# A change to a kernel

A Trainium2 kernel in Tile. Each change is traced through the code before it is run; then its result is given, and at the end why.

## The inputs

From the reference program:

~~~python
D_MODEL = 1024
BATCH = 1
SEQ = 1024
DEPTH = 1
DEC_BATCH = 1
DEC_SEQ = 64
PAST_LEN = 512
CHUNK = 64
Q_BLOCK = 128
D_MIX = D_MODEL
D_ATTN = D_MIX // 2
D_SSM = D_MIX - D_ATTN
N_HEADS = 8
QK_NOPE = 64
QK_ROPE = 32
V_DIM = D_ATTN // N_HEADS
KV_LORA = 256
Q_LORA = 768
ROPE_THETA = 10000.0
SSM_GROUP = 16
N_SSM_GROUPS = D_SSM // SSM_GROUP
SSM_STATE = 64
D_FF = 4 * D_MODEL
D_IN = Q_LORA + KV_LORA + QK_ROPE + D_SSM
SPLITS = (Q_LORA, Q_LORA + KV_LORA, Q_LORA + KV_LORA + QK_ROPE)
SOFTMAX_SCALE = (QK_NOPE + QK_ROPE) ** -0.5
EPS = 1e-6
NEG_INF = -1e30
kernel_name = "hybrid_mla_s5_streaming_step"
_first_inputs = setup_inputs
_narrow_inputs = setup_inputs
~~~

The reference program's inputs, by name, type and shape:

~~~text
x_prompt: float32 [1, 1024, 1024]
x_sample: float32 [1, 64, 1024]
cache_kv_latent: float32 [1, 1, 512, 256]
cache_k_rope: float32 [1, 1, 512, 32]
state_ssm_re: float32 [1, 1, 32, 64]
state_ssm_im: float32 [1, 1, 32, 64]
g_mix: float32 [1, 1024]
w_in: float32 [1, 1024, 1568]
g_q_a: float32 [1, 768]
w_q_up: float32 [1, 768, 768]
g_kv_a: float32 [1, 256]
w_kv_up: float32 [1, 256, 1024]
a_re: float32 [1, 32, 64]
a_im: float32 [1, 32, 64]
log_step: float32 [1, 32]
b_re: float32 [1, 32, 64, 16]
b_im: float32 [1, 32, 64, 16]
c_re: float32 [1, 32, 16, 64]
c_im: float32 [1, 32, 16, 64]
d_skip: float32 [1, 512]
w_glu: float32 [1, 512, 512]
g_attn_out: float32 [1, 512]
g_ssm_out: float32 [1, 512]
w_out: float32 [1, 1024, 1024]
g_mlp: float32 [1, 1024]
w_up: float32 [1, 1024, 4096]
w_down: float32 [1, 4096, 1024]
g_final: float32 [1024]
~~~

## The kernel

This version passes the check below. Parts that the changes do not touch are left out, as marked.

~~~python
import math
from contextlib import ExitStack
import numpy as np
import concourse.bass as bass
import concourse.tile as tile
from concourse import mybir
from concourse._compat import with_exitstack
F32 = mybir.dt.float32
F32R = mybir.dt.float32r
I32 = mybir.dt.int32
AF = mybir.ActivationFunctionType
ALU = mybir.AluOpType
PSUM = bass.MemoryType.PSUM
NT = 1088
# ... lines 15 to 17 left out
CH = [(0, 384), (384, 384), (768, 320)]
EPS = 1e-6
# ... lines 20 to 23 left out
def tile_hybrid_step(ctx: ExitStack, tc: tile.TileContext, I: dict, O: dict):
    nc = tc.nc
    act, dve, pool, pe = nc.scalar, nc.vector, nc.gpsimd, nc.tensor
    const = ctx.enter_context(tc.tile_pool(name="const", bufs=1))
    pages = ctx.enter_context(tc.tile_pool(name="pages", bufs=NPAGE))
    pp_ = ExitStack()
    psum = pp_.enter_context(tc.tile_pool(name="psum", bufs=4, space=PSUM))
    def pg(shape, name, dt=F32):
        return pages.tile(shape, dt, tag="pg", name=name)
    ps1 = psum
    def psb(name):
        return ps1.tile([128, 512], F32, tag="b", name=name)
    def psa(name):
        return ps1.tile([128, 2, 512], F32, tag="a", name=name, bufs=2)
    def lo_sub(eng, out, src, hi):
        eng.tensor_tensor(out, src, hi, op=ALU.subtract)
    def f(ap):
        return ap.bitcast(F32)
    ident = const.tile([128, 128], F32, name="ident")
# ... lines 43 to 45 left out
    g_at, g_ss, g_ml, g_fi = gains[:, 16:20], gains[:, 20:24], gains[:, 24:32], gains[:, 32:40]
# ... lines 47 to 49 left out
    act.activation(hpi, ones, AF.Copy, scale=math.pi / 2)
# ... lines 51 to 55 left out
    def tok_tiles(c0, n):
        return [(i, min(128, NT - 128 * i)) for i in range(c0 // 128, (c0 + n + 127) // 128)]
    def col_sums(ps, sq, c0, n, base=0):
        for i, m in tok_tiles(c0, n):
            pe.matmul(ps[:m, i:i + 1], lhsT=sq[:, 128 * i - base:128 * i - base + m], rhs=ones, start=True, stop=True)
    def rsqrt_col(out, ps, dim, tmp, pre=None, eps=EPS):
        v, t = tmp
        if pre is None:
            dve.tensor_scalar(v, ps, 1.0 / dim, eps, op0=ALU.mult, op1=ALU.add)
        else:
            dve.scalar_tensor_tensor(v, ps, 1.0 / dim, pre, op0=ALU.mult, op1=ALU.mult)
            dve.tensor_scalar(v, v, EPS, None, op0=ALU.add)
        act.activation(out, v, AF.Sqrt)
        dve.reciprocal(out, out)
        dve.tensor_tensor(t, out, out, op=ALU.mult)
        dve.scalar_tensor_tensor(t, t, -0.5, v, op0=ALU.mult, op1=ALU.mult)
        dve.scalar_tensor_tensor(out, t, 1.5, out, op0=ALU.add, op1=ALU.mult)
    def rows_from(dst, col, c0, n, name):
        ps = psb(name)
        for i, m in tok_tiles(c0, n):
            pe.transpose(ps[:, 128 * i - c0:128 * i - c0 + m], col[:m, i:i + 1].to_broadcast([m, 128]), ident[:m, :m])
        act.copy(dst, ps[:, :n])
# ... lines 78 to 88 left out
    ph1t = pt_.enter_context(tc.tile_pool(name="ph1t", bufs=1))
# ... lines 90 to 104 left out
    def mm_u(half, ps, i, kt):
        if i < 8:
            lh = xh[kt // 2][:, kt % 2, 128 * i:128 * i + 128]
            ll = xl[kt // 2][:, kt % 2, 128 * i:128 * i + 128]
        else:
            lh, ll = xsh[:, kt], xsl[:, kt]
        w = wu_pg[half][kt // 4]
        rh, rl = w[:, 0, kt % 4], w[:, 1, kt % 4]
# ... lines 113 to 117 left out
        wr = st([128, 4, 272], f"wur{half}{k}")
# ... lines 119 to 128 left out
        c0 = 16 * half
# ... lines 130 to 152 left out
    def cq_evac(mt, ci, ps):
        c0, n = CH[ci]
# ... lines 155 to 157 left out
        else:
            s_ = ph1t.tile([128, 384], F32, name=f"sqq{mt}_{ci}", tag="sqt", bufs=2)
            act.activation(s_[:, :n], ps[:, :n], AF.Square)
            pool.tensor_tensor(sq_q[:, c0:c0 + n], sq_q[:, c0:c0 + n], s_[:, :n], op=ALU.add)
    def mm_x1(ps, w, c0, n, kt):
        lh, ll = w[0][:, 128 * kt:128 * kt + 128], w[1][:, 128 * kt:128 * kt + 128]
        rh, rl = xh[kt // 2][:, kt % 2, c0:c0 + n], xl[kt // 2][:, kt % 2, c0:c0 + n]
# ... lines 165 to 175 left out
    def square(kt):
# ... lines 177 to 179 left out
        else:
            sq = st([128, NT], f"sq{kt}")
# ... lines 182 to 184 left out
    for kt in range(8):
# ... lines 186 to 205 left out
        act.activation(xhk, xr, AF.Copy, scale=g_mix[:, kt:kt + 1])
# ... lines 207 to 211 left out
        for ci, (c0, n) in enumerate(CH):
# ... lines 213 to 221 left out
    for ci in [2, 0, 1]:
# ... lines 223 to 233 left out
    for q, c in ((slice(0, 128), slice(0, 8)), (slice(0, 64), slice(8, 9)), (slice(0, 128), slice(9, 10))):
        rsqrt_col(rcol[q, c], psx[q, c], 1024, [t[q, c] for t in ctmp])
    pool.tensor_tensor(xsr, xsr, g_mix[:, :, None].to_broadcast([128, 8, 128]), op=ALU.mult)
    act.copy(xsh, xsr)
    lo_sub(dve, xsl, xsr, f(xsh))
# ... lines 239 to 249 left out
    for i in range(NF, 9):
# ... lines 251 to 253 left out
        ps = psb(f"pu{i}")
        for kt in range(8):
# ... lines 256 to 258 left out
    nc.sync.dma_start(sp, I["ssm"][:, 0:608])
    spb = raw1([128, 512], "spb")
    nc.sync.dma_start(spb, I["ssm"][:, 608:1120])
# ... lines 262 to 266 left out
    nc.sync.dma_start(iot, I["iot"])
# ... lines 268 to 279 left out
    def stt(out, a, s, b, o1, o2):
        dve.scalar_tensor_tensor(out, a, s, b, op0=o1, op1=o2)
    def exp_small(y):
# ... lines 283 to 287 left out
        stt(r, n, -0.693359375, yc, ALU.mult, ALU.add)
        stt(r, n, 2.12194440e-4, r, ALU.mult, ALU.add)
        dve.tensor_scalar(q, r, 1.0 / 5040, None, op0=ALU.mult)
        for k in (720, 120, 24, 6, 2, 1):
            stt(q, q, 1.0 / k, r, ALU.add, ALU.mult)
# ... lines 293 to 295 left out
        stt(e2, q, 1.0, ei.bitcast(F32), ALU.add, ALU.mult)
        return e2
    def round_(out, a, scale=None):
        if scale is None:
            ts2(out, a, MAGIC, MAGIC, ALU.add, ALU.subtract)
        else:
            ts2(out, a, scale, MAGIC, ALU.mult, ALU.add)
            dve.tensor_scalar(out, out, MAGIC, None, op0=ALU.subtract)
    dt = exp_small(ls)
    y_ = small()
    tt(y_, ar, dt, ALU.mult)
    mag = exp_small(y_)
# ... lines 308 to 313 left out
    stt(rr, kk, -C1, ang, ALU.mult, ALU.add)
    stt(rr, kk, -C2, rr, ALU.mult, ALU.add)
    stt(rr, kk, -C3, rr, ALU.mult, ALU.add)
# ... lines 317 to 320 left out
    act.activation(cs, ab, AF.Sin, bias=hpi, scale=-1.0)
# ... lines 322 to 360 left out
    dve.reciprocal(den, den)
# ... lines 362 to 371 left out
    cfr_b = cfr[:, :, None].to_broadcast([128, 16, 16])
    cfi_b = cfi[:, :, None].to_broadcast([128, 16, 16])
# ... lines 374 to 385 left out
    def ssm_pair(p):
# ... lines 387 to 389 left out
        for table, n, (xr_, xi_), raw, ra, rb in (
                (pwr, 4, (Bb[:, 0, p], Bb[:, 1, p]), Wr, slice(0, 2), slice(1, 3)),
                (pw, 5, (c_re[:, p], c_im[:, p]), Hr, slice(0, 3, 2), slice(1, 4, 2))):
            for k, x, rows in ((0, xr_, ra), (2, xi_, rb)):
                pool.tensor_tensor(pr[:, k:k + 2, :n], x[:, None, None, :].to_broadcast([128, 2, n, 16]),
                                   table[:, rows, p][:, :, :, None].to_broadcast([128, 2, n, 16]), op=ALU.mult)
            for g in range(2):
                q = slice(64 * g, 64 * g + 64)
                pool.tensor_tensor(raw[q, :, :, 16 * g:16 * g + 16], pr[q, 0:2, :n], pr[q, 2:4, :n], op=ALU.subtract)
        yield
        pk = psb(f"pk{p}")
        for r in range(2):
            pe.transpose(pk[:, 128 * r:128 * r + 128], Wr[:, r].rearrange("p t c -> p (t c)"), ident)
# ... lines 403 to 412 left out
        lo_sub(dve, Wl, pk[:, 0:256], f(Wh))
        kk = par[:32, 1600:1856].rearrange("p (r c) -> p r c", r=2)
        act.copy(kk[:, 0], pk[:32, 256:384])
        lo_sub(dve, kk[:, 1], pk[:32, 256:384], f(kk[:, 0]))
# ... lines 417 to 419 left out
        lo_sub(pool, Hl.rearrange("p (r c) -> p r c", r=2), Hr[:, :, 1:5].rearrange("p r l c -> p r (l c)"),
               f(Hh).rearrange("p (r c) -> p r c", r=2))
        act.copy(Uh, Up)
        lo_sub(pool if '2' in AB else dve, Ul, Up, f(Uh))
# ... lines 424 to 426 left out
        act.activation(rt, iot, AF.Identity, scale=0.0, bias=rho[:, p:p + 1])
        act.activation(rt[:, 256:257], iot[:, 0:1], AF.Copy, scale=0.0)
# ... lines 429 to 432 left out
        act.activation(tA, iot, AF.Copy, scale=fhp)
        act.activation(tB, iot, AF.Copy, scale=fhp, bias=MAGIC)
        stt(tA, tB, MAGIC, tA, ALU.subtract, ALU.subtract)
        stt(tA, iot, nfl[:, p:p + 1], tA, ALU.mult, ALU.add)
        act.activation(tB, tA, AF.Copy, bias=MAGIC)
        stt(tA, tB, MAGIC, tA, ALU.subtract, ALU.subtract)
        act.activation(tab[:, 0], tA, AF.Sin, scale=6.2831850)
        act.activation(tab[:, 1], tA, AF.Sin, scale=-6.2831850)
        act.activation(tB, tA, AF.Abs)
        act.activation(tab[:, 2], tB, AF.Sin, bias=hpi, scale=-6.2831850)
        yield
        V = psa(f"V{p}")
# ... lines 445 to 451 left out
        sin_c, cos_c = tab[:, 0:2, 1:], tab[:, 2, 1:][:, None, :].to_broadcast([128, 2, 271])
# ... lines 453 to 457 left out
        act.activation(A[:, :, 0], iot[:, 0:2], AF.Copy, scale=0.0)
# ... lines 459 to 467 left out
        lo_sub(pool if '3' in AB else dve, Sl, A, f(Sh))
        yield
        Y = psb(f"Y{p}")
# ... lines 471 to 474 left out
        for j, (lh, rh) in enumerate(ops):
            pe.matmul(Y[:, 0:272], lhsT=lh, rhs=rh, start=(j == 0), stop=(j == len(ops) - 1))
        stt(Up, Up, dsk[:, p:p + 1], Y[:, 0:272], ALU.mult, ALU.add)
# ... lines 478 to 481 left out
    def ssm_done(n):
        return ssm_next[0] >= n and not any(p < n for p, _ in ssm_live)
    def tick(n=1):
        for _ in range(n):
# ... lines 486 to 490 left out
            for group in (ssm_live, others):
                for g in list(group):
                    try:
                        next(g[1])
# ... lines 495 to 500 left out
    def stats_q():
        psq = psb("psq")
        col_sums(psq, sq_q, 0, NT)
        dve.tensor_tensor(rx2, rcol, rcol, op=ALU.mult)
        for q, c in ((slice(0, 128), slice(0, 8)), (slice(0, 64), slice(8, 9))):
            rsqrt_col(rc2[q, c], psq[q, c], 768, [t[q, c] for t in ctmp], rx2[q, c])
            dve.tensor_tensor(rc2[q, c], rc2[q, c], rcol[q, c], op=ALU.mult)
        for out, s_ in ((qsc, SCALE), (qsn, -SCALE)):
            dve.tensor_scalar(out, rc2[:, 0:9], s_, None, op0=ALU.mult)
# ... lines 510 to 513 left out
    w_nxt = load_split(I["w_a"][3], 1024, "wa1")
    for i in range(9):
        ps = psb(f"pv{i}")
        for kt in range(8):
# ... lines 518 to 524 left out
    def split_cq(kt):
# ... lines 526 to 530 left out
        lo_sub(pool if str(kt) in '5' else dve, cql[kt // 2][:, kt % 2], src, f(cqh[kt // 2][:, kt % 2]))
    latr = [None, None]
    for mt in range(1, 8):
        w_cur = w_nxt
        if mt < 7:
            w_nxt = load_split(I["w_a"][(mt + 3) % 8], 1024, f"wa{mt + 1}")
        else:
            w_nxt = load_split(I["w_q"][0], 768, "wq0")
# ... lines 539 to 547 left out
        if mt < 7:
            for ci, (c0, n) in enumerate(CH):
                ps = psb(f"pq{mt}_{ci}")
# ... lines 551 to 557 left out
        else:
            pt = [psb(f"pq{mt}_{ci}") for ci in range(3)]
            for kt in range(8):
                for ci, (c0, n) in enumerate(CH):
                    mm_x1(pt[ci], w_cur, c0, n, kt)
            for ci, (c0, n) in enumerate(CH):
                act.copy(latr[1][:, c0:c0 + n], pt[ci][:, :n])
                tick(T1)
    for kt in range(6):
        if not (SPM and kt < 2):
            split_cq(kt)
    def mm_q(ps, w, c0, n, kt):
        lh, ll = w[0][:, 128 * kt:128 * kt + 128], w[1][:, 128 * kt:128 * kt + 128]
        rh, rl = cqh[kt // 2][:, kt % 2, c0:c0 + n], cql[kt // 2][:, kt % 2, c0:c0 + n]
        pe.matmul(ps[:, :n], lhsT=lh, rhs=rh, start=(kt == 0), stop=False)
        pe.matmul(ps[:, :n], lhsT=lh, rhs=rl, start=False, stop=False)
        pe.matmul(ps[:, :n], lhsT=ll, rhs=rh, start=False, stop=(kt == 5))
    def stats_kv():
        pskv = psb("pskv")
        for ci, (c0, n) in enumerate(CH):
            s2 = ph1t.tile([128, 384], F32, name=f"s2{ci}", tag="sqt", bufs=2)
            s3 = ph1t.tile([128, 384], F32, name=f"s3{ci}", tag="sqt", bufs=2)
            act.activation(s2[:, :n], latr[0][:, c0:c0 + n], AF.Square)
            act.activation(s3[:, :n], latr[1][:, c0:c0 + n], AF.Square)
            pool.tensor_tensor(s2[:, :n], s2[:, :n], s3[:, :n], op=ALU.add)
            col_sums(pskv, s2, c0, n, c0)
        for q, c in ((slice(0, 128), slice(0, 8)), (slice(0, 64), slice(8, 9))):
            rsqrt_col(rc3[q, c], pskv[q, c], 256, [t[q, c] for t in ctmp], rx2[q, c])
            dve.tensor_tensor(rc3[q, c], rc3[q, c], rcol[q, c], op=ALU.mult)
    def latent(ci):
        c0, n = CH[ci]
        skv = ph1t.tile([128, 384], F32, name=f"skv{ci}", tag="sqt", bufs=2)
        rows_from(skv[:, :n], rc3, c0, n, f"pskvr{ci}")
        for mt in range(2):
            z = latr[mt][:, c0:c0 + n]
            stt(z, z, g_kv[:, mt:mt + 1], skv[:, :n], ALU.mult, ALU.mult)
            nc.sync.dma_start(O["lat"][:, mt, c0:c0 + n], z)
            act.copy(lat_h[:, mt, c0:c0 + n], z)
            lo_sub(pool, lat_l[:, mt, c0:c0 + n], z, f(lat_h[:, mt, c0:c0 + n]))
# ... lines 597 to 605 left out
    yT = [None, None]
    YO = [8, 0, 1, 2, 3, 4, 5, 6, 7]
    def y_out(j):
        yT[j] = pg([128, 2, NT], f"yT{j}")
        for i in YO:
            yk = ph1t.tile([128, 8, 32], F32, name=f"yk{j}_{i}", tag="sqt", bufs=2)
# ... lines 612 to 619 left out
            pt = psb(f"pyt{j}_{i}")
            for k in range(2):
                pe.transpose(pt[:, 128 * k:128 * k + 128],
                             yk.rearrange("p q c -> p (q c)")[:, 128 * k:128 * k + 128], ident)
            yield
            if i < 8:
                act.activation(yT[j][:, :, 128 * i:128 * i + 128], pt[:, 0:256].rearrange("p (k c) -> p k c", k=2),
                               AF.Gelu_apprx_tanh)
            else:
                for k in range(2):
                    act.activation(yT[j][:, k, 1024:1088].rearrange("p (t c) -> p t c", c=16),
# ... lines 631 to 634 left out
    for mt in range(6):
# ... lines 636 to 638 left out
        if mt < 5:
            w_nxt = load_split(I["w_q"][mt + 1], 768, f"wq{mt + 1}")
        else:
            w_nxt = load_split(I["w_k"], 1024, "wk_")
        if mt == 0:
            pt = [psb(f"pqn{mt}_{ci}") for ci in range(3)]
            for kt in range(6):
                for ci, (c0, n) in enumerate(CH):
# ... lines 647 to 650 left out
        if mt in (0, 2):
# ... lines 652 to 655 left out
        for ci, (c0, n) in enumerate(CH):
            if mt == 0:
                ps = pt[ci]
            else:
                ps = psb(f"pqn{mt}_{ci}")
# ... lines 661 to 669 left out
    def rotate():
        for c0, n in CH[::-1]:
            c = slice(c0, c0 + n)
            ca, ta = (st([128, 2, 384], f"{x}{c0}")[:, :, :n] for x in ("ca", "ta"))
            nc.sync.dma_start(ca, I["qcs"][:, :, c])
            yield
            pool.tensor_tensor(ta, ca, rot[0][:, c][:, None, :].to_broadcast([128, 2, n]), op=ALU.mult)
            dve.tensor_tensor(ca, ca, rot[1][:, c][:, None, :].to_broadcast([128, 2, n]), op=ALU.mult)
# ... lines 678 to 687 left out
            lo_sub(pool, qrl[:, :, c0:c0 + m], ta[:, :, 0:m], f(qrh[:, :, c0:c0 + m]))
    def rotated_sample(ta):
        ps = psb("pqr1")
        for j in range(2):
            pe.transpose(ps[:64, 128 * j:128 * j + 128], ta[:, j], ident)
# ... lines 693 to 697 left out
        ps = psb("pqr2")
        for h in range(8):
            pe.transpose(ps[:32, 64 * h:64 * h + 64], X[:, 32 * h:32 * h + 32], ident[:64, :64])
        act.copy(QK[0:32, 576:1088], ps[:32])
        act.copy(QK[64:96, 576:1088], ps[:32])
        lo_sub(dve, QK[32:64, 576:1088], ps[:32], f(QK[0:32, 576:1088]))
# ... lines 704 to 708 left out
    wvh, wvl = load_split(I["w_v"], 1024, "wv_")
    vn = ph1.tile([64, 4, 2, 128], F32R, name="vn")
    clr = raw1([128, 2, 512], "clr")
    nc.sync.dma_start(clr, I["cl"])
    def mm_kv(o, ops, k):
        (lh, ll), (rh, rl) = ops
        pe.matmul(o, lhsT=lh, rhs=rh, start=(k == 0), stop=False)
        pe.matmul(o, lhsT=lh, rhs=rl, start=False, stop=False)
        pe.matmul(o, lhsT=ll, rhs=rh, start=False, stop=(k == 1))
    def w_kv(kt, mt):
        col = 256 * mt + 128 * kt
        return wkh[:, col:col + 128], wkl[:, col:col + 128]
# ... lines 721 to 724 left out
    lo_sub(pool, cl[:, 1], clr, f(cl[:, 0]))
    kc = [pg([128, 4, 512], f"kc{r}", F32R) for r in range(2)]
    for mt in range(4):
        ps = psb(f"pkc{mt}")
        for kt in range(2):
            mm_kv(ps, (w_kv(kt, mt), (cl[:, 0, kt], cl[:, 1, kt])), kt)
        act.copy(kc[0][:, mt], ps)
        lo_sub(dve, kc[1][:, mt], ps, f(kc[0][:, mt]))
# ... lines 733 to 738 left out
    l4r = pw[:, 0, :, 4][:, :, None].to_broadcast([128, 16, 2])
    l4i = pw[:, 1, :, 4][:, :, None].to_broadcast([128, 16, 2])
# ... lines 741 to 756 left out
    nc.sync.dma_start(mraw, I["mrow"])
    act.copy(mrow, mraw)
    def rope_keys():
        for z in (kT_h, kT_l):
            pool.memset(f(z[0:32, 1]), 0.0)
        for g in range(2):
            pkr = psb(f"pkr{g}")
            for i in range(4):
                pe.transpose(pkr[:32, 128 * i:128 * i + 128], kr[:, 4 * g + i], ident)
            yield
            for r0, b in ((64, 0), (32, 1)):
                o = slice(512 * g, 512 * g + 512)
                act.copy(kT_h[r0:r0 + 32, b, o], pkr[:32])
                lo_sub(dve, kT_l[r0:r0 + 32, b, o], pkr[:32], f(kT_h[r0:r0 + 32, b, o]))
            yield
    kp, vp = [None, None], [None, None]
    def keys(mt, ci):
        c0, n = CH[ci]
        ps = psb(f"pk_{mt}_{c0}")
        for kt in range(2):
# ... lines 777 to 779 left out
        if n > m:
            act.copy(kn[0][:, mt], ps[:, m:n])
            lo_sub(dve, kn[1][:, mt], ps[:, m:n], f(kn[0][:, mt]))
    def values_new(i):
        ps = psb(f"pv{i}")
        m = 64 if i == 8 else 128
        for kt in range(2):
            c = slice(128 * i, 128 * i + m)
# ... lines 788 to 793 left out
    def split_v(v, ps):
        z = ps.rearrange("p (k c) -> p k c", k=4)
        act.copy(v[:, :, 0], z)
        lo_sub(dve, v[:, :, 1], z, f(v[:, :, 0]))
# ... lines 798 to 804 left out
    for mt in range(4):
# ... lines 806 to 814 left out
    def head_rows(h):
        if h % 2 == 0:
            return slice(0, 64), 64, slice(0, 96)
        return slice(64, 128), 32, slice(0, 128)
    def load_v(src, nj, name, h, rows=128, dst=None, j0=0):
        if VHP and rows == 128 and nj == 8:
            (pool if VHP == 1 else dve).tensor_copy(dst[:rows, j0:j0 + nj, 0:64], src)
        else:
            act.copy(dst[:rows, j0:j0 + nj, 0:64], src)
        lo_sub(pool, dst[:rows, j0:j0 + nj, 64:128], src, f(dst[:rows, j0:j0 + nj, 0:64]))
    staged = {}
    NMP = 0; STP = 1; VHP = 2
    def stage(mt):
        out = []
        for src, x in ((qn, "q"), (kp, "k")):
# ... lines 830 to 835 left out
            lo_sub(dve if STP == 3 and mt > 0 else pool, t[:, 1, 0:NP], z, f(t[:, 0, 0:NP]))
            out.append(t)
        staged[mt] = out
    for j in range(2):
        for b in range(2):
            rn, c = slice(64 * b, 64 * b + 64), slice(64 * b, 64 * b + 64)
            src, o = qn[j][rn, :, NP:NT], slice(2 * j, 2 * j + 2)
            act.copy(qs[0][rn, o, c], src)
            lo_sub(pool, qs[1][rn, o, c], src, f(qs[0][rn, o, c]))
# ... lines 845 to 847 left out
    for r0 in (0, 32):
        for a in range(2):
            nc.sync.dma_start(ckr[r0:r0 + 32, a, 32 * a:32 * a + 256], I["ckr"][:, 256 * a:256 * a + 256])
    pkr = psb("pkrs")
    pe.transpose(pkr[:32, 0:128], kr[:, 8], ident)
# ... lines 853 to 859 left out
    lo_sub(dve, KR[64:96], ckr[0:32], f(KR[0:32]))
    def sample_pair(mt):
        S = psa(f"Ss{mt}")
# ... lines 863 to 876 left out
        act.activation(Pt.rearrange("p (a c) -> p a c", a=2), Sf, AF.Exp, bias=nm, scale=qsc[:, 8:9],
                       accum_out=rs[:, 8, mt:mt + 1])
        rv = rs[:, 8, mt:mt + 1]
        dve.reciprocal(rv, rv)
        yield
        PT = [st([128, 5, 128], f"PTs{x}{mt}", F32R) for x in "hl"]
        tr = psb(f"trs{mt}")
        tn = psb(f"trn{mt}")
        for j in range(4):
            c0 = 320 * (j // 2) + 128 * (j % 2)
            pe.transpose(tr[:, 128 * j:128 * j + 128], Pt[:, c0:c0 + 128], ident)
        pe.transpose(tn[:64, 0:128], Pt[:, 256:320], ident)
        for q, j, src in ((slice(0, 128), slice(0, 4), tr.rearrange("p (j q) -> p j q", j=4)),
                          (slice(0, 64), slice(4, 5), tn[:64, None, 0:128])):
            act.copy(PT[0][q, j], src)
            lo_sub(dve, PT[1][q, j], src, f(PT[0][q, j]))
        yield
        po = psb(f"pos{mt}")
# ... lines 895 to 902 left out
        for b in range(2):
            rn = slice(64 * b, 64 * b + 64)
            act.activation(o[rn, 0:64], po[rn, 64 * b:64 * b + 64], AF.Copy, scale=rv[rn])
            stt(o[0:64, 64 * b:64 * b + 64], po[rn, 128 + 64 * b:192 + 64 * b], rv[rn], o[rn, 0:64], ALU.mult, ALU.add)
        yield
        pt = psb(f"pot{mt}")
        pe.transpose(pt[:, 0:64], o[0:64], ident[:64, :64])
# ... lines 910 to 913 left out
    def hpump():
# ... lines 915 to 919 left out
        for g in list(heads):
# ... lines 921 to 923 left out
            try:
                next(g[0])
# ... lines 926 to 930 left out
    def direct(h):
        rn = head_rows(h)[0]
        for z, (hi, lo) in ((qn[0], (qT_h[h], qT_l[h])), (kp[0], (kT_h[:, h], kT_l[:, h]))):
            act.copy(hi[rn], z[rn, 0, 0:NP])
            lo_sub(dve if h == 0 else pool, lo[rn], z[rn, 0, 0:NP], f(hi[rn]))
    def rope_queries(h):
        _, r0, _ = head_rows(h)
# ... lines 938 to 952 left out
    for mt in range(4):
        for ci in range(2):
# ... lines 955 to 961 left out
    for i in range(4):
        ps = psb(f"pvc{i}")
        c = slice(128 * i, 128 * i + 128)
        for kt in range(2):
# ... lines 966 to 977 left out
    while h < 4 or heads:
# ... lines 979 to 983 left out
        elif len(heads) == 0 or NV == 1:
            next(nv, None)
# ... lines 986 to 990 left out
    for _ in nv:
        pass
# ... lines 993 to 996 left out
    aT = [pg([128, 2, NT], "aT0"), None]
# ... lines 998 to 1012 left out
    def head_load(h):
        rn, r0, rk = head_rows(h)
        b, mt = h % 2, h // 2
# ... lines 1016 to 1019 left out
        for x, (hi, lo) in enumerate(((qT_h[b], qT_l[b]), (kT_h[:, b], kT_l[:, b]))):
            for j, dst in enumerate((hi, lo)):
# ... lines 1022 to 1026 left out
    def scores(h, i):
        _, _, rk = head_rows(h)
        b = h % 2
        W = 128 * (i + 1)
        S = psb(f"S{h}_{i}")[:, None, :] if i in SB else psa(f"S{h}_{i}")
        q = slice(128 * i, 128 * i + 128)
# ... lines 1033 to 1046 left out
        Pt = p2([128, NP], F32, f"P{h}_{i}", "P", 3)
        return Pt, lambda: act.activation(Pt[:, 0:W], Sf, AF.Exp, bias=nm, scale=qsc[:, i:i + 1], accum_out=rs[:, i, h:h + 1])
    def transposes(h, i, Pt, PTh, PTl):
        c = slice(128 * (i % 2), 128 * (i % 2) + 128)
        for j0 in range(0, i + 1, 4):
            nj = min(4, i + 1 - j0)
            tr = psb(f"tr{h}_{i}_{j0}")
            for j in range(nj):
                pe.transpose(tr[:, 128 * j:128 * j + 128], Pt[:, 128 * (j0 + j):128 * (j0 + j) + 128], ident)
            src = tr[:, 0:128 * nj].rearrange("p (j q) -> p j q", q=128)
            act.copy(PTh[:, j0:j0 + nj, c], src)
            lo_sub(dve, PTl[:, j0:j0 + nj, c], src, f(PTh[:, j0:j0 + nj, c]))
    def values(h, g, PTh, PTl, vh):
        po = psb(f"po{h}_{g}")
        nj = 2 * g + 2
        c = slice(0, 256)
# ... lines 1063 to 1067 left out
        kt = h // 2
        r = slice(64 * (h % 2), 64 * (h % 2) + 64)
        o = aT[kt // 2][r, kt % 2, 256 * g:256 * g + 256]
# ... lines 1071 to 1073 left out
    sq_a = const.tile([128, NT], F32, name="sq_a", tag="sqc")
    def squares(kt, c0, n):
        a = aT[kt // 2][:, kt % 2, c0:c0 + n]
        if kt == 0:
            act.activation(sq_a[:, c0:c0 + n], a, AF.Square)
        else:
            t = p2([128, 512], F32, f"sa{kt}_{c0}", "ri", 2)
            act.activation(t[:, :n], a, AF.Square)
            pool.tensor_tensor(sq_a[:, c0:c0 + n], sq_a[:, c0:c0 + n], t[:, :n], op=ALU.add)
    def norm_pair(kt):
        dve.reciprocal(rinv[:, :, 2 * kt:2 * kt + 2], rs[:, 0:8, 2 * kt:2 * kt + 2])
        ri = []
        for g in range(2):
            ri.append(p2([128, 512], F32, f"ri{kt}_{g}", "ri", 2).rearrange("p (i h c) -> p i h c", i=4, h=2))
            pool.tensor_copy(ri[g], rinv[:, 4 * g:4 * g + 4, 2 * kt:2 * kt + 2][:, :, :, None].to_broadcast([128, 4, 2, 64]))
        yield
        for g in range(2):
            ps = psb(f"pri{kt}_{g}")
            for i in range(4):
                pe.transpose(ps[:, 128 * i:128 * i + 128], ri[g][:, i].rearrange("p h c -> p (h c)"), ident)
            a = aT[kt // 2][:, kt % 2, 512 * g:512 * g + 512]
# ... lines 1095 to 1097 left out
    def sample_out(j):
        act.copy(aT[j][:, :, 1024:1088], aS[:, 2 * j:2 * j + 2])
# ... lines 1100 to 1106 left out
    glu_in = []
    def glu_load():
        for j in range(2):
            h_, l_ = pg([128, 2, NT], f"yh{j}", F32R), pg([128, 2, NT], f"yl{j}", F32R)
            for k in range(2):
                act.copy(h_[:, k], yT[j][:, k])
                lo_sub(pool, l_[:, k], yT[j][:, k], f(h_[:, k]))
                yield
            w = pg([128, 2, 1024], f"wg{j}", F32R)
            split_w(p2([128, NP], F32, f"wgr{j}", "P", 3), w, I["w_glu"][j], "a", "p")
            glu_in.append((h_, l_, w))
            yield
    def back(n):
        h, i, Pt = pend.pop(0)
        if i % 2 == 0:
            k = ORD.index(i) // 2 % 2
            PTs[h, i // 2] = [pg([128, 8, 256], f"PT{x}{h}_{i}", F32R) if k else
                              p2([128, NBS[0], 256], F32R, f"PT{x}{h}_{i}", f"PT{x}", 1) for x in "hl"]
            for z in PTs[h, i // 2]:
                pool.memset(f(z[:, i + 1, 0:128]), 0.0)
        transposes(h, i, Pt, *PTs[h, i // 2])
        ready.append((h, i))
    def flush():
        for g in list(later):
            try:
                next(g)
            except StopIteration:
                later.remove(g)
        while ready:
            h, i = ready.pop(0)
            if i % 2 == 1:
                values(h, i // 2, *PTs.pop((h, i // 2)), vhs[h])
            if h % 2 == 1 and i == ORD[7]:
                later.append(norm_pair(h // 2))
    ready, later = [], []
    GS, GM = 48, 1
    for n, (h, i) in enumerate(items):
        ip = n % 8
        if ip == 2 and h % 2 == 1 and h < 7:
            stage(h // 2 + 1)
        if ip == 4 and h < 7:
            vhs[h + 1] = head_load(h + 1)
        if (h, ip) == (4, 0):
            aT[1] = pg([128, 2, NT], "aT1")
            sample_out(1)
        if n == GS:
            gl = glu_load()
        if n > GS and n % GM == 0:
            next(gl, None)
        Pt, ex = scores(h, i)
        pend.append((h, i, Pt))
        if len(pend) > LAG:
            back(n)
            flush()
        ex()
    while pend:
        flush()
        back(0)
    while ready or later:
        flush()
    pb.close()
    pr_.close()
    pq_.close()
    pc = ExitStack()
    ph3 = pc.enter_context(tc.tile_pool(name="ph3", bufs=1))
    def rq(shape, name, dt=F32):
        return ph3.tile(shape, dt, name=name, tag="rq", bufs=6)
    def t384(name):
        return rq([128, 512], name)
    def wr4(shape, name, dt=F32):
        return ph3.tile(shape, dt, name=name, tag="wr", bufs=4)
    def wo4(shape, name, dt=F32):
        return ph3.tile(shape, dt, name=name, tag="wo", bufs=6)
    def load3(src, name, kind, he="a", le="p"):
        if kind == "p":
            w = pg([128, 2, 1024], name, F32R)
            split_w(wo4([128, 1024], name + "r"), w, src, he, le)
            return [w[:, x] for x in range(2)]
        w = [wr4([128, 1024], f"{name}{x}", F32R) for x in "hl"]
        raw = wo4([128, 1024], name + "r")
        nc.sync.dma_start(raw, src)
# ... lines 1188 to 1224 stand in the diff
                z = src[kt // 2][:, kt % 2, c0:c0 + n]
                stt(z, z, gain[:, kt:kt + 1], rows[:, c0:c0 + n], ALU.mult, ALU.mult)
                hh_ = hi[kt // 2][:, kt % 2, c0:c0 + n]
                if str(kt) in NHE[name]:
                    dve.tensor_copy(hh_, z)
                else:
                    act.copy(hh_, z)
                lo_sub(pool if str(kt) in NLE[name] else dve, lo[kt // 2][:, kt % 2, c0:c0 + n], z, f(hh_))
            yield
    WHE, WLE = '02', '2357'
    def wo_load(kt):
# ... lines 1236 to 1262 stand in the diff
    psum = ctx.enter_context(tc.tile_pool(name="psum2", bufs=4, space=PSUM))
    dram = ctx.enter_context(tc.tile_pool(name="spill", bufs=1, space=bass.MemoryType.DRAM))
    def psa(name):
        return psum.tile([128, 2, 512], F32, tag="a", name=name)
    def psb(name):
        return psa(name)[:, 0]
    def rows_from(dst, col, c0, n, name):
        ps = psb(name)
        for i, m in tok_tiles(c0, n):
            pe.transpose(ps[:, 128 * i - c0:128 * i - c0 + m], col[:m, i:i + 1].to_broadcast([m, 128]), ident[:m, :m])
        act.copy(dst, ps[:, :n])
    live = []
    def pump(n=1):
        for _ in range(n):
            for g in list(live):
                try:
                    next(g)
                except StopIteration:
                    live.remove(g)
    def wo_part(w, zh, zl_, c, t, mp):
        c0 = NH * t + NC * c
        ps = psa(f"pw{c}{t}_{mp}")
        for k in range(2):
            m_ = slice(128 * (2 * mp + k), 128 * (2 * mp + k) + 128)
            o = ps[:, k, :NC]
            for kt in range(4):
                rh, rl = zh[kt // 2][:, kt % 2, c0:c0 + NC], zl_[kt // 2][:, kt % 2, c0:c0 + NC]
                pe.matmul(o, lhsT=w[kt][0][:, m_], rhs=rh, start=(kt == 0), stop=False)
                pe.matmul(o, lhsT=w[kt][0][:, m_], rhs=rl, start=False, stop=False)
                pe.matmul(o, lhsT=w[kt][1][:, m_], rhs=rh, start=False, stop=(kt == 3))
        o = hp[c][t][:, 2 * mp:2 * mp + 2]
# ... lines 1294 to 1302 stand in the diff
        wo2.extend(wo_load(4 + kt) for kt in range(4))
    wo2 = []
    parts = [(c, t) for c in range(2) for t in range(2)]
    order = [(c, t, mp) for mp in range(4) for c, t in parts]
    for c, t, mp in order[:2]:
        wo_part(wo, ah, al, c, t, mp)
    live.append(ssm_norm())
    for c, t, mp in order[2:]:
        wo_part(wo, ah, al, c, t, mp)
    while live:
        pump()
    SEQ = "XYXYXZX"
    GO = [1, 2, 3, 4, 5, 6, 7, 0]
    SETS = [(0, 1), *((n,) for n in range(2, 16)), (0, 1), *((16 + 2 * g + jp,) for g in GO for jp in range(2))]
    def w_stream():
        raws = {}
        def load(j):
            if j < len(SETS) and j not in raws:
                raws[j] = [[wr4([128, 2, 512], f"wr{j}_{n}{y}") for y in range(2)] for n in SETS[j]]
                for y in range(2):
                    for n, raw in zip(SETS[j], raws[j]):
                        nc.sync.dma_start(raw[y], (I["w_up"][n] if n < 16 else I["w_dn"][n - 16])[:, y:y + 3:2])
        for j, ns in enumerate(SETS):
            load(j)
            ss = [ph3.tile([128, 512], F32, name=f"ws{j}_{n}", tag="ws", bufs=2) for n in ns]
            for i in range(7):
                for n, raw, s_ in zip(ns, raws[j], ss):
                    a11, a12, a21, a22 = (raw[q % 2][:, q // 2] for q in range(4))
                    src = s_
                    if i == 0:
                        src = a11
                    elif i == 1:
                        dve.tensor_tensor(s_, a21, a22, op=ALU.add)
                    elif i == 2:
                        dve.tensor_tensor(s_, s_, a11, op=ALU.subtract)
                    elif i == 3:
                        dve.tensor_tensor(s_, a12, s_, op=ALU.subtract)
                    elif i == 4:
                        dve.tensor_tensor(a21, a11, a21, op=ALU.subtract)
                        src = a21
                    else:
                        src = (a12, a22)[i - 5]
                    if i == 6 and j == len(SETS) - 1:
                        w = const.tile([128, 2, 512], F32R, name=f"wl{j}_{i}", tag="sqc")
                    else:
                        w = wo4([128, 2, 512], f"wl{j}_{n}_{i}", F32R)
                    act.copy(w[:, 0], src)
                    late = j > 0 and len(ns) > 1 and i in (2, 4) and n == 0
                    lo_sub(dve if late else pool, w[:, 1], src, f(w[:, 0]))
                    if i == (2 if len(ns) == 1 else 4) and n == ns[-1] and len(SETS[min(j + 1, len(SETS) - 1)]) == 1:
                        load(j + 1)
                    yield w
            del raws[j]
    wst = w_stream()
    ahead = []
    def w_next():
        w = ahead.pop(0)
        ahead.extend([x for x in [next(wst, None)] if x is not None])
        return w
    hs = dram.tile([128, 8, NT], F32, name="hs")
    rd = [dram.tile([2, 128, 7, NH], F32, name=f"rd{g}") for g in range(8)]
    TT = 68
    col = [ph3.tile([128, 8], F32, name=f"col{j}") for j in range(4)]
    Hop = [[], []]
    def sums(sq, name):
        ps = psb(name + "s")
        for t in range(2):
            for j in range(4):
                pe.matmul(ps[:TT, 4 * t + j:4 * t + j + 1], lhsT=sq[:, t, TT * j:TT * j + TT], rhs=ones,
                          start=True, stop=True)
        return ps
    def inv_rows(ps, name):
        rsqrt_col(col[0][:TT], ps[:TT, 0:8], 1024, [t[:TT] for t in col[1:3]])
        yield
        pr_ = psa(name + "r")
        for t in range(2):
            for j in range(4):
                pe.transpose(pr_[:, t, TT * j:TT * j + TT], col[0][:TT, 4 * t + j:4 * t + j + 1].to_broadcast([TT, 128]),
                             ident[:TT, :TT])
        rows = rq([128, 2, NC], name + "rows")
        act.copy(rows, pr_[:, :, :NC])
        return rows
    nsq = []
    def norm_sq(c, t, mp, part):
        if mp == 1:
            part[c, t] = rq([128, 4, NC], f"ns{c}{t}a")
            act.activation(part[c, t], hp[c][t][:, 0:4], AF.Square)
        elif mp == 3:
            s1, s2 = part[c, t], rq([128, 4, NC], f"ns{c}{t}b")
            act.activation(s2, hp[c][t][:, 4:8], AF.Square)
# ... lines 1393 to 1396 left out
            c0 = NH * t + NC * c
            nc.sync.dma_start(hs[:, :, c0:c0 + NC], hp[c][t])
    def mlp_norm(c):
        sq = nsq[c]
        rows = yield from inv_rows(sums(sq, f"n{c}"), f"n{c}")
        yield
        def quarter(k, t):
            for kt in range(4 * k, 4 * k + 4):
                z = hp[c][t][:, kt]
                stt(z, z, g_ml[:, kt:kt + 1], rows[:, t], ALU.mult, ALU.mult)
            return hp[c][t][:, 4 * k:4 * k + 4]
        def operand(src, le):
            h = pg([128, 2, 4, NC], f"ho{c}_{len(Hop[c])}", F32R)
            act.copy(h[:, 0], src)
            lo_sub(le, h[:, 1], src, f(h[:, 0]))
# ... lines 1412 to 1436 left out
    def three(o, l, r, first, last):
        (lh, ll), (rh, rl) = l, r
        pe.matmul(o, lhsT=lh, rhs=rh, start=first, stop=False, skip_group_check=True)
        pe.matmul(o, lhsT=lh, rhs=rl, start=False, stop=False, skip_group_check=True)
        pe.matmul(o, lhsT=ll, rhs=rh, start=False, stop=last, skip_group_check=True)
    def up_product(w, o, i, c, first):
        for kt in range(4):
# ... lines 1444 to 1446 left out
    def relu2(z):
        stt(z, z, 0.0, z, ALU.max, ALU.mult)
    def up_evac(i, o, z):
# ... lines 1450 to 1455 left out
        else:
            z = z(0, 1)
            act.activation(z, o, AF.Relu)
            stt(z, o, 0.0, z, ALU.max, ALU.mult)
    def up_sums(b, parts):
        g, k = b // 2, b % 2
        rc, re = rq([128, 2, NH], f"rc{b}"), rq([128, 2, NH], f"re{b}")
# ... lines 1463 to 1474 left out
    for _ in range(4):
        ahead.append(next(wst))
# ... lines 1477 to 1485 left out
    def rr_load(n):
        for m in range(rr_n[0], min(n + 1, 56)):
            g, i = divmod(m, 7)
            rrs[m] = rq([128, 2, NH], f"rr{g}_{i}")
# ... lines 1490 to 1492 left out
    def t_stream():
        for g in range(8):
            Top[g] = []
            for i in range(7):
                rr_load(7 * g + i + 1)
                z = rrs.pop(7 * g + i)
                h = pg([128, 2, 2, NH], f"to{g}_{i}", F32R)
                act.copy(h[:, 0], z)
                lo_sub(dve, h[:, 1], z, f(h[:, 0]))
# ... lines 1502 to 1505 left out
    def up_pair(c):
        rt = [hold[:, s_] if c == 0 else rq([128, 2, 2, NC], f"rb{s_}") for s_ in range(2)]
        made = {}
        for i, x in enumerate(SEQ):
            first = x not in made
            if first:
                made[x] = psa(f"{x}p{c}")
            for s_ in range(2):
# ... lines 1514 to 1516 left out
                o = made[x][:, s_, :NC]
                up_product(w, o, i, c, first)
                up_evac(i, o, lambda k, q: rt[s_][:, k, q])
            pump()
            if c == 1 and 1 <= i < 5:
                next(tst)
        return rt
    def up_set(b):
        rt = [rq([128, 2, NH], f"r{x}{b}") for x in "ab"]
        made = {}
        for i, x in enumerate(SEQ):
            w = w_next()
            first = x not in made
            if first:
                made[x] = psa(f"{x}{b}")
# ... lines 1532 to 1537 left out
        for _ in up_sums(b, [(slice(0, NH), [t[:, q] for t in rt for q in range(2)])]):
            pass
# ... lines 1540 to 1543 left out
    def pair_sums():
        for s_ in range(2):
            yield from up_sums(s_, [(c_, [t[:, k, q] for k in range(2) for q in range(2)])
                                    for c_, t in ((slice(0, NC), hold[:, s_]), (slice(NC, NH), rt[s_]))])
            yield
    live.append(pair_sums())
    q4 = [[pg([128, 4, NH], f"q{k}{t}") for t in range(2)] for k in range(2)]
    begun = set()
    def residual(k, t, h):
        z = rq([128, 2, NH], f"rs{k}{t}{h}")
        j = 4 * k + 2 * h
        nc.sync.dma_start(z, hs[:, j:j + 2, NH * t:NH * t + NH])
# ... lines 1556 to 1571 left out
    for g in range(8):
        for jp in range(2):
# ... lines 1574 to 1576 left out
            for i, x in enumerate(SEQ):
                w = w_next()
                while g == 0 and jp == 0 and len(Top[0]) < min(7, i + 2):
                    next(tst)
                for jl in range(2):
                    first = (x, jl) not in made
                    if first:
                        made[x, jl] = psa(f"d{x}{g}{jp}{jl}")
# ... lines 1585 to 1588 left out
                if (jp == 0 and i >= 3) or (jp == 1 and i < 3):
                    next(tst, None)
# ... lines 1591 to 1595 left out
    ws = [w_next() for _ in range(7)]
    sqp = rq([128, 2, 2, NC], "sqp")
    rows = rq([128, 2, 2, NC], "frows")
# ... lines 1599 to 1602 left out
    def products(i, c, jls=(0, 1)):
        x = SEQ[i]
        if x not in made[c]:
            made[c][x] = psa(f"d{x}7{c}")
        for jl in jls:
            dn_product(ws[i], made[c][x][:, jl, :NC], 7, i, jl, c, i == SEQ.index(x))
    def take(i, c, jls=slice(0, 2)):
        (k, t), = TAKE[i]
        z = chunk(k, t, c, slice(2 + jls.start, 2 + jls.stop))
        dve.tensor_tensor(z, made[c][SEQ[i]][:, jls, :NC], z, op=ALU.add)
    def early(c, t):
        z = rq([128, 2, 2, NC], f"fp{c}{t}")
        for k in range(2):
            act.activation(z[:, k], chunk(k, t, c, slice(0, 2)), AF.Square)
        pool.tensor_tensor(z[:, 0], z[:, 0], z[:, 1], op=ALU.add)
        pool.tensor_tensor(sqp[:, c, t], z[:, 0, 0], z[:, 0, 1], op=ALU.add)
    def square_f(c, t, k, js=slice(0, 2)):
        if (c, t, k) not in fs:
            fs[c, t, k] = wr4([128, 2, NC], f"fs{c}{t}{k}")
        act.activation(fs[c, t, k][:, js], chunk(k, t, c, slice(2 + js.start, 2 + js.stop)), AF.Square)
    def gain_f(c, t, k, h):
        for m in (2 * h, 2 * h + 1):
            z = chunk(k, t, c, m)
            act.activation(z, z, AF.Copy, scale=g_fi[:, 4 * k + m:4 * k + m + 1])
# ... lines 1627 to 1636 left out
    def norm_f(ps, t):
        v, o = ps[:TT, t, NC:NC + 4], col[t][:TT, 0:4]
        dve.tensor_scalar(v, v, 1.0 / 1024, EPS, op0=ALU.mult, op1=ALU.add)
        act.activation(o, v, AF.Sqrt)
        yield
        dve.reciprocal(o, o)
        dve.tensor_tensor(v, v, o, op=ALU.mult)
        stt(v, v, -0.5, o, ALU.mult, ALU.mult)
        stt(o, v, 1.5, o, ALU.add, ALU.mult)
    def rows_f(ps, t):
        for j in range(4):
            pe.transpose(ps[:, t, TT * j:TT * j + TT], col[t][:TT, j:j + 1].to_broadcast([TT, 128]), ident[:TT, :TT])
    def out_f(c, t, k, h, e):
        (nc.scalar if e else nc.sync).dma_start(O["y"][:, 4 * k + 2 * h:4 * k + 2 * h + 2, NH * t + NC * c:NH * t + NC * c + NC],
                                                chunk(k, t, c, slice(2 * h, 2 * h + 2)))
    def mul_pool(c, t, k, h):
        z = chunk(k, t, c, slice(2 * h, 2 * h + 2))
        pool.tensor_tensor(z, z, rows[:, c, t][:, None, :].to_broadcast([128, 2, NC]), op=ALU.mult)
        out_f(c, t, k, h, 0)
    def mul_dve(ps, c, t, k, m):
        z = chunk(k, t, c, m)
        stt(z, z, g_fi[:, 4 * k + m:4 * k + m + 1], ps[:, t, :NC], ALU.mult, ALU.mult)
    KH = [(k, h) for h in range(2) for k in range(2)]
    with tc.manual_schedule():
# ... lines 1661 to 1689 left out
        fin = psa("fin")
        col_sum(fin[:, 1, NC:], fs[0, 1, 0][:, 0])
        n01 = norm_f(fin, 1)
        next(n01)
        add_f(0, 0, 0)
        next(n01, None)
# ... lines 1696 to 1701 left out
        act.copy(rows[:, 0, 1], fin[:, 1, :NC])
# ... lines 1703 to 1710 left out
        next(n00)
        next(n00, None)
# ... lines 1713 to 1716 left out
        act.copy(rows[:, 0, 0], fin[:, 0, :NC])
# ... lines 1718 to 1725 left out
        for j in range(2):
            take(4, 1, slice(j, j + 1))
            square_f(1, 1, 1, slice(j, j + 1))
        ps = made[1]["Y"]
# ... lines 1730 to 1740 left out
        for j in range(2):
            take(5, 1, slice(j, j + 1))
            square_f(1, 0, 0, slice(j, j + 1))
# ... lines 1744 to 1746 left out
        next(n11)
        products(6, 1, (0,))
        take(6, 1, slice(0, 1))
        square_f(1, 0, 1, slice(0, 1))
        next(n11, None)
        gain_f(1, 0, 0, 0)
        products(6, 1, (1,))
        take(6, 1, slice(1, 2))
        square_f(1, 0, 1, slice(1, 2))
# ... lines 1756 to 1763 left out
        next(n10)
        rows_f(fin, 1)
        act.copy(rows[:, 1, 1], fin[:, 1, :NC])
# ... lines 1767 to 1770 left out
        next(n10, None)
# ... lines 1772 to 1776 left out
        act.copy(rows[:, 1, 0], fin[:, 0, :NC])
# ... lines 1778 to 1791 left out
def _constants(perm):
# ... lines 1793 to 1798 left out
    for k, t in enumerate((cos, sin)):
# ... lines 1800 to 1806 left out
    return {"ident": np.eye(128, dtype=f4), "kcs": kcs, "qcs": qcs, "mrow": mrow,
            "iot": np.broadcast_to(iot, (128, 272))}
def _layout(i):
# ... lines 1810 to 1818 left out
    col = lambda v: v.reshape(-1, 128).T
    d["gains"] = np.concatenate([col(a[k].reshape(-1)) for k in
# ... lines 1821 to 1823 left out
    tiles = lambda m, kt: m.reshape(kt, 128, -1, 128).transpose(2, 1, 0, 3).reshape(-1, 128, kt * 128)
# ... lines 1825 to 1839 left out
    s_ = lambda v: v.reshape(16, 2, 64).transpose(1, 2, 0).reshape(128, 16)
    rep = lambda v: s_(np.repeat(v.reshape(32, 1), 64, 1))
    b_ = lambda v: v.reshape(16, 2, 64, 16).transpose(1, 2, 0, 3).reshape(128, 256)
    dsk = np.tile(a["d_skip"][0].reshape(16, 32).T, (4, 1))
    d["ssm"] = np.concatenate([
        s_(a["a_re"][0]), s_(a["a_im"][0]), rep(a["log_step"][0]), dsk,
        s_(a["state_ssm_re"][0, 0]), s_(a["state_ssm_im"][0, 0]),
# ... lines 1847 to 1850 left out
def _build(nc, shapes):
    I = {k: nc.dram_tensor(f"in_{k}_dram", s, F32, kind="ExternalInput").ap() for k, s in shapes.items()}
    O = {k: nc.dram_tensor(f"out_{k}_dram", s, F32, kind="ExternalOutput").ap() for k, s in _OUTS.items()}
    with tile.TileContext(nc, schedule_with_timeline_sim=True) as tc:
        tile_hybrid_step(tc, I, O)
# ... lines 1856 to 1874 left out
~~~

## The check

Each version is built for the chip and then run in the instruction-level simulator with its race detector on. The run must end, and the outputs must be finite and agree with the reference within bounds. A version can fail by a data race, a semaphore race, a deadlock, NaN or inf, wrong values, a read of memory that it has not written, or a refusal by the build. The simulator fills memory that was never written with NaN and refuses most reads of bytes that still belong to an earlier tile. Tile gives a tile its slot at its first write; tiles of one tag take their slots in the order in which the code first writes them, while other ready work may be reordered; a deadlock over slots is found when the kernel is built.

## Change 1, to the kernel above

~~~diff
--- before.py
+++ after.py
@@ -1188,37 +1188,47 @@
         (act.copy if he == "a" else dve.tensor_copy)(w[0], raw)
         lo_sub(dve if le == "d" else pool, w[1], raw, f(w[0]))
         return w
-    cth = [ph3.tile([128, 9], F32, name=f"cth{j}") for j in range(3)]
+    cth = ph3.tile([128, 10], F32, name="cth")
     sq_s = rq([128, NT], "sq_s")
     def col_rsqrt(ps, dim, eps=EPS):
-        for m, c in ((128, slice(0, 8)), (64, slice(8, 9))):
-            rsqrt_col(cth[0][:m, c], ps[:m, c], dim, [t[:m, c] for t in cth[1:]], eps=eps)
-    def glu(mt):
+        v, o = ps[:, 0:9], cth[:, 0:9]
+        dve.tensor_scalar(v, v, 1.0 / dim, eps, op0=ALU.mult, op1=ALU.add)
+        act.activation(o, v, AF.Sqrt)
+        dve.reciprocal(o, o)
+        dve.tensor_tensor(v, v, o, op=ALU.mult)
+        stt(v, v, -0.5, o, ALU.mult, ALU.mult)
+        stt(o, v, 1.5, o, ALU.add, ALU.mult)
+    def norm_sums(name, sq):
+        ps = psb(name)
+        dve.memset(ps[:, 8:9], 1.0)
+        col_sums(ps, sq, 0, NT)
+        return ps
+    def glu(mt, ci, beside):
+        c0, n = CH[ci]
         w = glu_in[mt // 2][2]
-        for ci, (c0, n) in enumerate(CH):
-            ps = psb(f"pg{mt}_{ci}")
-            for kt in range(4):
-                col = 512 * (mt % 2) + 128 * kt
-                lh, ll = w[:, 0, col:col + 128], w[:, 1, col:col + 128]
-                rh, rl = (glu_in[kt // 2][x][:, kt % 2, c0:c0 + n] for x in range(2))
-                pe.matmul(ps[:, :n], lhsT=lh, rhs=rh, start=(kt == 0), stop=False)
-                pe.matmul(ps[:, :n], lhsT=lh, rhs=rl, start=False, stop=False)
-                pe.matmul(ps[:, :n], lhsT=ll, rhs=rh, start=False, stop=(kt == 3))
-            sg = t384(f"sg{mt}_{ci}")
-            act.activation(sg[:, :n], ps[:, :n], AF.Tanh, scale=0.5)
-            y_ = yT[mt // 2][:, mt % 2, c0:c0 + n]
-            stt(y_, sg[:, :n], 1.0, y_, ALU.add, ALU.mult)
-            if mt == 0:
-                act.activation(sq_s[:, c0:c0 + n], y_, AF.Square)
-            else:
-                s_ = t384(f"ss{mt}_{ci}")
-                act.activation(s_[:, :n], y_, AF.Square)
-                pool.tensor_tensor(sq_s[:, c0:c0 + n], sq_s[:, c0:c0 + n], s_[:, :n], op=ALU.add)
+        ps = psb(f"pg{mt}_{ci}")
+        for kt in range(4):
+            col = 512 * (mt % 2) + 128 * kt
+            lh, ll = w[:, 0, col:col + 128], w[:, 1, col:col + 128]
+            rh, rl = (glu_in[kt // 2][x][:, kt % 2, c0:c0 + n] for x in range(2))
+            pe.matmul(ps[:, :n], lhsT=lh, rhs=rh, start=(kt == 0), stop=False)
+            pe.matmul(ps[:, :n], lhsT=lh, rhs=rl, start=False, stop=False)
+            pe.matmul(ps[:, :n], lhsT=ll, rhs=rh, start=False, stop=(kt == 3))
+        next(beside, None)
+        sg = t384(f"sg{mt}_{ci}")
+        act.activation(sg[:, :n], ps[:, :n], AF.Tanh, scale=0.5)
+        y_ = yT[mt // 2][:, mt % 2, c0:c0 + n]
+        stt(y_, sg[:, :n], 1.0, y_, ALU.add, ALU.mult)
+        if mt == 0:
+            act.activation(sq_s[:, c0:c0 + n], y_, AF.Square)
+        else:
+            act.activation(sg[:, :n], y_, AF.Square)
+            pool.tensor_tensor(sq_s[:, c0:c0 + n], sq_s[:, c0:c0 + n], sg[:, :n], op=ALU.add)
     NHE = dict(pra='2', prs='x')
     NLE = dict(pra='012', prs='13')
     def normed(src, gain, rows, hi, lo, name):
         for ci, (c0, n) in enumerate(CH):
-            rows_from(rows[:, c0:c0 + n], cth[0], c0, n, f"{name}{ci}")
+            rows_from(rows[:, c0:c0 + n], cth, c0, n, f"{name}{ci}")
             yield
         for ci, (c0, n) in enumerate(CH):
             for kt in range(4):
@@ -1236,27 +1246,46 @@
         return load3(I["w_out"][kt], f"wo{kt}", "ppwwpppp"[kt], "d" if str(kt) in WHE else "a",
                      "p" if str(kt) in WLE else "d")
     wo = [wo_load(kt) for kt in range(4)]
-    glu(0)
-    psn = psb("psn_a")
-    col_sums(psn, sq_a, 0, NT)
-    col_rsqrt(psn, 512)
-    glu(1)
-    ah = [pg([128, 2, NT], f"ah{j}", F32R) for j in range(2)]
-    al = [pg([128, 2, NT], f"al{j}", F32R) for j in range(2)]
-    na = normed(aT, g_at, sq_a, ah, al, "pra")
-    for _ in range(3):
-        next(na)
     NH, NC = NT // 2, NT // 4
     hp = [[pg([128, 8, NC], f"hp{c}{t}") for t in range(2)] for c in range(2)]
     for c in range(2):
         for t in range(2):
             c0 = NH * t + NC * c
             nc.sync.dma_start(hp[c][t], I["x"][:, :, c0:c0 + NC].rearrange("k p c -> p k c"))
-    glu(2)
-    next(na)
-    glu(3)
-    for _ in na:
-        pass
+    ah = [pg([128, 2, NT], f"ah{j}", F32R) for j in range(2)]
+    al = [pg([128, 2, NT], f"al{j}", F32R) for j in range(2)]
+    def norm_a():
+        for _ in range(3):
+            yield
+        ps = norm_sums("psn_a", sq_a)
+        col_rsqrt(ps, 512)
+        yield
+        yield
+        rows = [psa(f"pra{j}") for j in range(2)]
+        for ci, (c0, n) in enumerate(CH):
+            for i, m in tok_tiles(c0, n):
+                pe.transpose(rows[ci // 2][:, ci % 2, 128 * i - c0:128 * i - c0 + m],
+                             cth[:m, i:i + 1].to_broadcast([m, 128]), ident[:m, :m])
+        yield
+        for ci, (c0, n) in enumerate(CH):
+            for kt in range(4):
+                z = aT[kt // 2][:, kt % 2, c0:c0 + n]
+                stt(z, z, g_at[:, kt:kt + 1], rows[ci // 2][:, ci % 2, :n], ALU.mult, ALU.mult)
+                hh_, ll_ = (x[kt // 2][:, kt % 2, c0:c0 + n] for x in (ah, al))
+                if kt == 2:
+                    dve.tensor_copy(hh_, z)
+                else:
+                    act.copy(hh_, z)
+                lo_sub(dve if kt == 3 else pool, ll_, z, f(hh_))
+                if kt % 2:
+                    yield
+    with tc.manual_schedule():
+        na = norm_a()
+        for mt in range(4):
+            for ci in range(3):
+                glu(mt, ci, na)
+        for _ in na:
+            pass
     sh = [pg([128, 2, NT], f"sh{j}", F32R) for j in range(2)]
     sl = [pg([128, 2, NT], f"sl{j}", F32R) for j in range(2)]
     pp_.close()
@@ -1294,9 +1323,7 @@
         dve.tensor_tensor(o, ps[:, :, :NC], o, op=ALU.add)
         pump()
     def ssm_norm():
-        psn = psb("psn_s")
-        col_sums(psn, sq_s, 0, NT)
-        col_rsqrt(psn, 512, 4 * EPS)
+        col_rsqrt(norm_sums("psn_s", sq_s), 512, 4 * EPS)
         yield
         yield
         yield from normed(yT, g_ss, sq_s, sh, sl, "prs")
~~~

### Trace

1. The hunks, in order.
- `cth`: three [128, 9] tiles become one [128, 10] tile. `col_rsqrt` works in place on PSUM `ps[:, 0:9]`.
- `norm_sums`: new. Takes a `psb`, memsets column 8, then calls `col_sums`.
- `glu`: one (mt, ci) per call, with `next(beside, None)` after the matmuls. `sg` is reused for the square (tag "rq").
- `normed`: passes `cth` where it passed `cth[0]`.
- `hp`: four "pg" tiles and their DMAs move ahead of all the glu work.
- `norm_a`: new generator. Rows stay in two `psa` tiles (tag "a"), and it writes `ah`/`al` (tag "pg").
- The whole interleaving now stands in `with tc.manual_schedule():`.
- `ssm_norm`: uses `norm_sums` and the new `col_rsqrt`.

2. `norm_sums`. Is any byte of `ps[:, 0:9]` unwritten when it is read? `col_sums` writes `ps[:m, i:i+1]` with m = 128 for i = 0..7 and m = 64 for i = 8. Partitions 64..127 of column 8 come from `dve.memset(ps[:, 8:9], 1.0)`, which precedes. The matmuls carry `start=True`, which per the Trainium skill's PSUM page clears bits and not data, so the 1.0 survives. Each column is a single matmul, so cleared bits cost nothing. Closed.

3. `col_rsqrt` arithmetic. v = s/dim + eps; o = 1/sqrt(v); v·o; then −0.5·v·o·o; then o·(1.5 + that). This is the Newton step of `rsqrt_col`. The PSUM page allows one PSUM tensor input per VectorE instruction. `dve.tensor_tensor(v, v, o)` has v in PSUM and o in SBUF, and both `stt` calls have the same split. The output is fp32. The spare rows give a finite 1/512 + eps. Closed.

4. `norm_a` rows. Indices: ci 0 goes to `rows[0][:, 0]`, ci 1 to `rows[0][:, 1]`, ci 2 to `rows[1][:, 0]`. Columns for ci 0 are i = 0..2 at 0, 128, 256. For ci 1 they are i = 3..5 at the same places. For ci 2, i = 6, 7 lie at 0 and 128, and i = 8 at 256..320, where n = 320. All are written before `[:, :n]` is read. Tag "a" has `bufs=2` and the score tiles are done, so both slots serve. The `stt` has z in SBUF, the scalar `g_at` in SBUF and one PSUM input. Closed.

5. `glu` reuse of `sg`. `stt(y_, sg, 1.0, y_)` reads it, then the Square overwrites it, and Tile tracks that write-after-read. "rq" demand falls. PSUM "b" has 4 slots. Each `pg` is read by the Tanh right after `next(beside)`, and `psn_a` takes one slot at most beside it. Its last read is in `col_rsqrt`. Closed.

6. Trips of the generator. Number the glu calls k = 0..11, with mt = k // 3.
- k = 0, 1, 2: the three bare yields.
- k = 3: sums and rsqrt. k = 4: nothing.
- k = 5: transposes.
- k = 6 (mt 2, ci 0): chunk 0, kt 0 and 1. First write of `ah0` and `al0`.
- k = 7 (mt 2, ci 1): kt 2 and 3. First write of `ah1` and `al1`.
- k = 8..11: chunks 1 and 2.

7. Question: are there "pg" slots for `ah`/`al` at k = 6 and 7? Pages still needed then:
- `aT` 2: scaled by `norm_a` through chunk 2.
- `yT` 2: updated by glu, then read by `ssm_norm`.
- `yh0`, `yl0`, `yh1`, `yl1`: 4, read by every glu as `glu_in[kt // 2][x]` up to k = 11.
- `wg1`: 1, read for mt 2 and 3. `wg0` was last read at k = 5.
- `wo` 2: kinds "pp" for kt 0 and 1, read by `wo_part` later.
- `hp` 4: first written by the DMAs earlier in the code, used in `wo_part` and the MLP.
The sum is 15. `ah0` and `al0` make 17 at k = 6, and `ah1` and `al1` make 19 at k = 7.

8. `NPAGE` is in a left-out line, but memory bounds it. One page holds [128, 2, 1088] fp32 = 8704 bytes. Open beside it is `ph3`:
- "rq" 6 × 4352 = 26112.
- "wr" 4 × 4096 = 16384.
- "wo" 6 × 4096 = 24576.
- "ws" 2 × 2048 = 4096.
Together 71168. The SBUF page gives about 208 KiB usable. Sixteen pages are 139264, and with `ph3` 210432, leaving about 2,400. The const tag "sqc" alone holds `sq_a` at 4352. So `NPAGE` is at most 15. Even against the full 224 KiB (229376), 19 pages are 165376, plus 71168 = 236544, too much. The k = 7 demand cannot be met under either limit.

9. How did the version before meet this? There too `hp` is first written before `ah`, and `next(na)` stands before `glu(3)`. But that code was outside any manual schedule, so the copies into `ah` could wait while the ready work of `glu(3)` went ahead and freed `wg1`, `yh` and `yl` (5 pages). The 15 pages then suffice. No contradiction with the passing code.

10. Can the wait resolve under `manual_schedule`, if the code order is kept per engine? `act.copy(hh_, z)` for `ah0` at k = 6 is issued on ScalarE before the Tanh of k = 6. It needs a page. Pages are freed first by the last reads of `wg1`/`yh`/`yl`, which are matmuls at k = 11. Those matmuls write `pg` tiles of tag "b", 4 slots. With k = 6, 7, 8 and 9 filling them, k = 10 needs the Tanh of k = 6, which stands behind the copy on ScalarE. That is a cycle. Even if two extra pages let k = 6 pass, at k = 7 `dve.tensor_copy(hh_, z)` for `ah1` on VectorE precedes the `stt(y_, sg, …)` of k = 7. `act.activation(sg, y_, Square)` then holds ScalarE before the Tanh of k = 8, so `pg` slots of k = 8..11 are kept and the `lo_sub` and `copy` work stays behind it. A builder that allocates in strict order has no page at that point at all.

11. `hp` moved earlier. When its DMAs come, 12 pages are held (`aT` 2, `yT` 2, `glu_in` 6, `wo` 2), and 4 more make 16. The last `hp` must wait for `wg0`, freed at k = 5. Outside the manual block this may float, but it only tightens the same shortage. `sh`/`sl` come later and add nothing.

12. `ssm_norm`: `psb` is by then `psa(name)[:, 0]`, so `ps[:, 0:9]` is valid. `cth` is rewritten after its readers, which Tile orders. Closed.

13. Weighing. Arithmetic, PSUM operands and written bytes hold up. The page count does not: `ah`/`al` are first written in fixed order while 15 pages are pinned, partly by glu work that stands later in the same fixed order. The remaining doubt is how `manual_schedule` treats order, since its definition is not printed. The forecast is a slot deadlock, found when the kernel is built.

Verdict before the run: it deadlocks (chance of passing: 10 in 100).

### Result

The version deadlocked.

~~~text
DeadlockException: Deadlock detected!
Tile wr0_00_6946 (needed by I-6950, InstDMACopy from kernel.py::1351) is waiting for a slot of tag 'wr' of pool 'ph3' (bufs=4); all of that tag's slots are held by wo2h_6115, wo2l_6116, wo3h_6121, wo3l_6122.
Tile ah0_6135 (needed by I-6288, InstTensorCopy from kernel.py::1278) is waiting for a slot of tag 'pg' of pool 'pages' (bufs=15); all of that tag's slots are held by aT0_4077, aT1_5003, hp00_6127, hp01_6128, hp10_6129, hp11_6130, wg1_5715, wo0_6105, wo1_6110, yT0_2960, yT1_3413, yh0_5537, yh1_5647, yl0_5538, yl1_5648.
Tile pg3_1_6370 (needed by I-6371, InstMatmult from kernel.py::1214) is waiting for a slot of tag 'b' of pool 'psum' (bufs=4); all of that tag's slots are held by pg2_0_6274, pg2_1_6298, pg2_2_6322, pg3_0_6346.
If the tiles on a line above must be live at the same time, raise bufs= for their tag or give some of them another tag.
  line 1899, in kernel: _build(nc, {k: v.shape for k, v in arrays.items()})
  line 1881, in _build: with tile.TileContext(nc, schedule_with_timeline_sim=True) as tc:
~~~

## Trying a fix

Step 7 found it; the message's tag 'pg' line confirms it, with `bufs=15`. `ah0` waits behind 15 holders, including `hp00` to `hp11`. Without those four, 11 pages remain and `ah`/`al` fit exactly. A repair must put the `hp` loads after the manual block.

~~~diff
--- before.py
+++ after.py
@@ -1249,8 +1249,4 @@
     NH, NC = NT // 2, NT // 4
     hp = [[pg([128, 8, NC], f"hp{c}{t}") for t in range(2)] for c in range(2)]
-    for c in range(2):
-        for t in range(2):
-            c0 = NH * t + NC * c
-            nc.sync.dma_start(hp[c][t], I["x"][:, :, c0:c0 + NC].rearrange("k p c -> p k c"))
     ah = [pg([128, 2, NT], f"ah{j}", F32R) for j in range(2)]
     al = [pg([128, 2, NT], f"al{j}", F32R) for j in range(2)]
@@ -1287,4 +1283,8 @@
         for _ in na:
             pass
+    for c in range(2):
+        for t in range(2):
+            c0 = NH * t + NC * c
+            nc.sync.dma_start(hp[c][t], I["x"][:, :, c0:c0 + NC].rearrange("k p c -> p k c"))
     sh = [pg([128, 2, NT], f"sh{j}", F32R) for j in range(2)]
     sl = [pg([128, 2, NT], f"sl{j}", F32R) for j in range(2)]
~~~

At k = 7 the pages are `aT` 2, `yT` 2, `yh`/`yl` 4, `wg1`, `wo` 2 and `ah`/`al` 4: exactly 15, with `wg0` released after k = 5. The `hp` tiles then take pages left by the glu operands. The later `sh`/`sl` demand is that of the passing version, outside the manual block. The risk is a fault hidden so far, such as the memset rows in `norm_sums`. A pass is likely. Chance of passing: 79 in 100.

The patched version passed the check.

The run confirms that the fixed block builds and computes right once `ah` and `al` find pages; it was not run on a chip. The patch cures the fault and gives up the early place of the `hp` loads, which the change had moved ahead of the glu work. "A repair must put the `hp` loads after the manual block" is too strong: behind the drained generator inside the block, the same pages are free.

## Why change 1 failed

Two rules decide the case. A slot is given at the first write, and the tiles of one tag are first written in code order, so `hp` comes before `ah`; the check's text states this. The order written inside `tc.manual_schedule()` is kept, which is inferred from its name and from the slots found waiting and held. Before the change no such order bound these lines, so, likely, ready glu work overtook a copy that waited for a page.

On a chip. The build stops while the instructions are being ordered, so no program exists and nothing reaches a chip.

The trace in hindsight. Steps 7 and 10 decided it, by the page count and the cycle at k = 6.

Step 5 is false where it closes tag `b` with "Each `pg` is read by the Tanh right after `next(beside)`": at k = 6 that Tanh stands behind a waiting copy. Step 10 corrects it.

Step 10's fallback, "Even if two extra pages let k = 6 pass", reaches a cycle but gives too weak a reason for it. Holding only the Tanh of k = 8 and later would leave the four slots of tag `b` to k = 8 to 11, and every matmul could run. What closes the cycle is `act.copy(hh_, z)` for kt = 3 at k = 7: its `stt` stands behind the waiting `dve.tensor_copy` of kt = 2, and the copy stands before the Tanh of k = 7. So k = 7 to 10 keep the four slots, and k = 11 waits.

Step 11 says too little of the `hp` loads with "only tightens the same shortage". Their four pages are the four by which the 19 of step 7 exceed 15: with the loads issued after the block, the patched version passed with the fixed order kept.

Step 8 worked around a left-out line; its bound of at most 15 equals the printed `bufs=15`. Steps 9 and 10 rested on a guess about `manual_schedule`, which the result bears out for the failing block. The runs showed no second fault.

To carry over. When a change fixes the order of interleaved work, count the slots of the shared tag at each first write inside the fixed block. Where the tiles exceed the slots, check that the release which that write waits for does not itself wait for the write, through an engine's order or through another tag. Tiles of that tag loaded before the block count as holders until their last use.
